# A change to a kernel

A Trainium2 kernel in raw Bass for eight cores. Each change is traced through the code before it is run; then its result is given, and at the end why.

## The inputs

From the reference program:

~~~python
D_MODEL = 2048
BATCH = 4
SEQ = 4096
DEPTH = 1
CONV_WIDTH = D_MODEL // 2
CONV_KERNEL = 31
ATTN_WIDTH = D_MODEL - CONV_WIDTH
N_HEADS = 16
HEAD_DIM = ATTN_WIDTH // N_HEADS
MIX_WIDTH = CONV_WIDTH + ATTN_WIDTH
DILATED_PATTERNS = ((128, 1), (512, 4), (2048, 16))
SPLITS = (CONV_WIDTH, CONV_WIDTH, CONV_WIDTH, ATTN_WIDTH, ATTN_WIDTH, ATTN_WIDTH, ATTN_WIDTH)
IN_WIDTH = sum(SPLITS)
SPLIT_POINTS = tuple(int(i) for i in np.cumsum(SPLITS)[:-1])
RMS_EPS = 1e-6
LN_EPS = 1e-5
MASK_VALUE = -1e30
def setup_inputs(seed: int = 0) -> dict:
    key = jax.random.key(seed)
    ks = jax.random.split(key, 13)
    f32 = jnp.float32
    nrm = lambda k, shape, scale: jax.random.normal(k, shape, f32) * scale
    return {
        "x": nrm(ks[0], (BATCH, SEQ, D_MODEL), 1.0),
        "norm_g": 1.0 + nrm(ks[1], (DEPTH, D_MODEL), 0.02),
        "w_in": nrm(ks[2], (DEPTH, D_MODEL, IN_WIDTH), D_MODEL ** -0.5),
        "conv_w": nrm(ks[3], (DEPTH, CONV_KERNEL, CONV_WIDTH), CONV_KERNEL ** -0.5),
        "conv_b": nrm(ks[4], (DEPTH, CONV_WIDTH), 0.01),
        "conv_norm_g": 1.0 + nrm(ks[5], (DEPTH, CONV_WIDTH), 0.02),
        "conv_norm_b": nrm(ks[6], (DEPTH, CONV_WIDTH), 0.01),
        "conv_pw_w": nrm(ks[7], (DEPTH, CONV_WIDTH, CONV_WIDTH), CONV_WIDTH ** -0.5),
        "conv_pw_b": nrm(ks[8], (DEPTH, CONV_WIDTH), 0.01),
        "q_norm_g": 1.0 + nrm(ks[9], (DEPTH, HEAD_DIM), 0.02),
        "k_norm_g": 1.0 + nrm(ks[10], (DEPTH, HEAD_DIM), 0.02),
        "w_out": nrm(ks[11], (DEPTH, MIX_WIDTH, D_MODEL), MIX_WIDTH ** -0.5),
    }
~~~

## The kernel

This version passes the check below. Parts that the changes do not touch are left out, as marked.

~~~python
import numpy as np
import ml_dtypes
from contextlib import ExitStack
import concourse.bass as bass
import concourse.mybir as mybir
from concourse.bass_utils import run_bass_kernel_spmd
F32 = mybir.dt.float32
BF16 = mybir.dt.bfloat16
ALU = mybir.AluOpType
AF = mybir.ActivationFunctionType
D = 2048
S = 4096
NB = 4
TPC = 2048
TB = 1024
IN_W = 7168
COL = dict(val=0, glu=1024, gate=2048, q=3072, k=4096, v=5120, bg=6144)
RMS_EPS = 1e-6
LN_EPS = 1e-5
SB_BASE = 16512
SB_END = 229344
NVT = 45
def by_place(ap):
    return ap.rearrange("p (r j) -> p r j", r=16)
def in_time(ap):
    return ap.rearrange("p (r j) -> p j r", r=16)
def by_time(ap):
    return ap.rearrange("p (j r) -> p r j", r=16)
def sl(start, count, step=1):
    return slice(start, start + (count - 1) * step + 1, step)
class Signal:
    def __init__(self, sem, step, known):
        self.sem, self.step, self.known = sem, step, known
        self.n, self.values = 0, {}
    def tick(self, *key):
        self.n += self.step
        self.values[key] = self.n
        return self.sem, self.step
    def at(self, *key):
        return self.sem, self.known.get(key, 1)
    def now(self):
        return self.sem, self.n
class Signals:
    def __init__(self, nc, es, known):
        self.nc, self.es, self.known, self.all = nc, es, known, {}
    def make(self, name, step=1):
        s = Signal(self.es.enter_context(self.nc.semaphore(name)), step, self.known.get(name, {}))
        self.all[name] = s
        return s
    def table(self):
        return {n: s.values for n, s in self.all.items()}
class Psum:
    def __init__(self, sg, known):
        self.full_sem = [sg.make(f"psum_full{u}").sem for u in range(12)]
        self.free_sem = [sg.make(f"psum_free{u}").sem for u in range(12)]
        self.before, self.place, self.known = [None] * 8, {}, known
        self.uses = [0] * 12
    def take(self, key, unit):
        banks = (unit,) if unit < 8 else (2 * unit - 16, 2 * unit - 15)
        held = {self.before[b] for b in banks if self.before[b]}
        self.uses[unit] += 1
        self.place[key] = (unit, self.uses[unit])
        for b in banks:
            self.before[b] = self.place[key]
        return [(self.free_sem[u], n) for u, n in sorted(held)]
    def unit(self, key):
        return (self.place.get(key) or self.known[key])[0]
    def filled(self, key):
        return self.full_sem[self.unit(key)], 1
    def freed(self, key):
        return self.free_sem[self.unit(key)], 1
    def full(self, key):
        unit, n = self.known.get(key, (8, 1))
        return self.full_sem[unit], n
    def done(self, key):
        unit, n = self.known.get(key, (8, 1))
        return self.free_sem[unit], n
class Mem:
    def __init__(self, nc):
        self.nc, self.n = nc, 0
    def at(self, name, shape, dt, off):
        self.n += 1
        size = int(np.prod(shape[1:])) * (2 if dt == BF16 else 4)
        end = off + (size + 31) // 32 * 32
        assert end <= SB_END, (name, end)
        return self.nc.alloc_sbuf_tensor_at(f"{name}_{self.n}", list(shape), dt, offset=off), end
def build_once(known, known_units):
    nc = bass.Bass("TRN2", target_bir_lowering=False)
    dt_in = lambda name, shape, dt=F32: nc.dram_tensor(name, list(shape), dt, kind="ExternalInput").ap()
    xe = dt_in("xe", [2 * TPC, D])
    gb = dt_in("gb", [128, D])
    w_in = dt_in("w_in", [D, IN_W])
    taps_d = dt_in("taps", [128, 8, 144])
    vecq_d = dt_in("vecq", [128, 3, 32])
    pwb_d = dt_in("pwb", [128, 8])
    qkg_d = dt_in("qkg", [128, 2])
    pw_d = dt_in("pw", [1024, 1024])
    w_out = dt_in("w_out", [D, D])
    flag_d = dt_in("flag", [128, 1])
    masks_d = dt_in("masks", [128, 4, 1024], BF16)
    ident_d = dt_in("ident", [128, 128], BF16)
    onesbd_d = dt_in("onesbd", [128, 128], BF16)
    onesq_d = dt_in("onesq", [128, 128], BF16)
    identq_d = dt_in("identq", [128, 32], BF16)
    out_d = nc.dram_tensor("out", [TPC, D], F32, kind="ExternalOutput").ap()
    kT_s = nc.dram_tensor("kT_s", [8, 128, 2 * TPC], BF16, kind="Internal").ap()
    v_s = nc.dram_tensor("v_s", [2 * TPC, 8, 132], BF16, kind="Internal").ap()
    h_s = nc.dram_tensor("h_s", [128, 16, TB], BF16, kind="Internal").ap()
    u_s = nc.dram_tensor("u_s", [2, 4, 32, 4, 264], BF16, kind="Internal").ap()
    sw_s = nc.dram_tensor("sw_s", [2, 4, 32, 4, 256], BF16, kind="Internal").ap()
    d_s = nc.dram_tensor("d_s", [4, 1, TB], F32, kind="Internal").ap()
    es = ExitStack()
    sg = Signals(nc, es, known)
    P = Psum(sg, known_units)
    mem = Mem(nc)
    pos = SB_BASE
    def keep(name, shape, dt):
        nonlocal pos
        t, pos = mem.at(name, shape, dt, pos)
        return t
    hTA = keep("hT", [128, 16, TB], BF16)
    wbuf, wpw = [], []
    for i in range(3):
        wpw.append(mem.at(f"wbufpw{i}", [128, 8, 1024], BF16, pos)[0])
        wbuf.append(keep(f"wbuf{i}", [128, 16, 512], BF16))
    hTB = mem.at("hTB", [128, 16, TB], BF16, pos)[0]
    mixT = keep("mixT", [128, 16, TB], BF16)
    ident = keep("ident", [128, 128], BF16)
    onesbd = keep("onesbd", [128, 128], BF16)
    onesq = keep("onesq", [128, 128], BF16)
    identq = keep("identq", [128, 32], BF16)
    taps = keep("taps", [128, 8, 144], BF16)
    vecq = keep("vecq", [128, 3, 32], F32)
    vec05 = keep("vec05", [128, 2, 32], F32)
    vec025 = keep("vec025", [128, 2, 32], F32)
    pwb05 = keep("pwb05", [128, 8], F32)
    qkg = keep("qkg", [128, 2], F32)
    flag = keep("flag", [128, 1], F32)
    u_tail = keep("u_tail", [128, 8, 4, 8], BF16)
    arena = pos
# ... lines 141 to 144 left out
    def region(specs, start):
        out, p = {}, start
        for name, count, shape, dt in specs:
            ts = []
            for i in range(count):
                t, p = mem.at(name + (str(i) if count > 1 else ""), shape, dt, p)
                ts.append(t)
            out[name] = ts if count > 1 else ts[0]
        return out, p
    NORM_SPEC = [("xt", 3, [128, D], F32), ("xn", 2, [128, D], BF16), ("gbt", 1, [128, D], F32), ("ss", 2, [128, 1], F32),
                 ("rs", 2, [128, 1], F32)]
    KV_SPEC = [("vnat", 1, [128, 8, 8, 2, 66], BF16), ("ksq", 2, [128, TB], BF16), ("kln", 2, [128, TB], F32),
# ... lines 157 to 160 left out
    cvy, py = region([("y", 1, [128, 32, 256], F32)], arena)
    y = cvy["y"]
    gth, pe_ = mem.at("gth", [128, TB], F32, py)
    cvb, pc = region([("ybf", 2, [128, 4, 256], BF16), ("ysq", 2, [128, 4, 256], BF16), ("th", 1, [128, TB], F32),
                      ("ubf", 2, [128, 4, 264], BF16), ("us", 2, [128, 4, 264], BF16), ("wt", 2, [128, 144, 32], BF16)], pe_)
    lnb, pl = region([("th2", 2, [128, 4, 256], F32), ("vp", 2, [128, 4, 256], F32), ("mean", 1, [128, 256], F32),
                      ("tmp", 1, [128, 256], F32), ("rstd", 1, [128, 256], F32), ("swb", 2, [128, 4, 256], BF16),
                      ("swT", 1, [128, 8, TB], BF16)], pe_)
    qb, pq = region([("qsq", 2, [128, TB], BF16), ("qln", 1, [128, TB], F32)], pl)
    assert max(pc, pq) <= SB_END - 8192
# ... lines 171 to 175 left out
    atb.update(atb2)
    assert pa <= SB_END - 8192
    PP = [nc.alloc_psum_tensor(f"PP{i}", [128, 1024], F32) for i in range(4)]
    PPb = [t.bitcast(BF16) for t in PP]
    def bank(b):
        return PP[b // 2][:, (b % 2) * 512:(b % 2) * 512 + 512]
    def bank_bf(b):
        return PPb[b // 2][:, (b % 2) * 1024:(b % 2) * 1024 + 1024].rearrange("p (c t) -> p c t", c=8)
    def pair(key):
        return PP[P.unit(key) - 8]
    consts_in = sg.make("consts_in", 16)
    vec05_made = sg.make("vec05_made")
    masks_in = sg.make("masks_in", 16)
    kv_w_in = [sg.make(f"kv_w_in{i}", 16) for i in range(4)]
    w_in_slot = [sg.make(f"w_in{i}", 16) for i in range(3)]
    x_in = [sg.make(f"x_in{i}", 16) for i in range(3)]
    gb_in = sg.make("gb_in", 16)
    s0_ss = sg.make("s0_ss")
    s0_ln = sg.make("s0_ln")
    s0_rs = sg.make("s0_rs")
    s0_xn = sg.make("s0_xn")
    ones_set = sg.make("ones_set")
    ksq_made = sg.make("ksq_made")
    kexp_made = sg.make("kexp_made")
    k_stored = [sg.make(f"k_stored{i}", 16) for i in range(2)]
    v_stored = sg.make("v_stored", 16)
    h_stored = sg.make("h_stored", 16)
    h_in = sg.make("h_in", 16)
    htail_made = sg.make("htail_made")
    u_made = sg.make("u_made")
    u_stored = sg.make("u_stored", 16)
    u_in = [sg.make(f"u_in{i}", 16) for i in range(2)]
    wt_made = sg.make("wt_made")
    taps_in = sg.make("taps_in", 16)
    taps_made = sg.make("taps_made")
    ybf_made = sg.make("ybf_made")
    ysq_made = sg.make("ysq_made")
    stat_added = sg.make("stat_added")
    var_made = sg.make("var_made")
    rstd_ln = sg.make("rstd_ln")
    rstd_made = sg.make("rstd_made")
    y_centred = sg.make("y_centred")
    y_scaled = sg.make("y_scaled")
    th2_made = sg.make("th2_made")
    vp_made = sg.make("vp_made")
    sw_stored = sg.make("sw_stored", 16)
    sw_in = sg.make("sw_in", 16)
    swish_made = sg.make("swish_made")
    gth_made = sg.make("gth_made")
    k_in = [sg.make(f"k_in{i}", 16) for i in range(2)]
    vt_in = [sg.make(f"vt_in{i}", 16) for i in range(2)]
    qsq_made = sg.make("qsq_made")
    qexp_made = sg.make("qexp_made")
    gate_tanh = sg.make("gate_tanh")
    mask_made = sg.make("mask_made")
    pv_made = sg.make("pv_made")
    den_in = sg.make("den_in", 16)
    rden_made = sg.make("rden_made")
    den_out = sg.make("den_out", 16)
    inv_in = sg.make("inv_in", 16)
    scale_made = sg.make("scale_made")
    mixb_made = sg.make("mixb_made")
    xr_in = [sg.make(f"xr_in{i}", 16) for i in range(3)]
    ot_made = sg.make("ot_made")
    ot_out = [sg.make(f"ot_out{i}", 16) for i in range(2)]
    loads = []
    for b in (2, 3):
        loads += [("conv", b, "val", 0), ("conv", b, "glu", 0), ("conv", b, "val", 1), ("conv", b, "glu", 1)]
        loads += [("conv", b, "gate", 0), ("conv", b, "gate", 1), ("attn", b, "q", 0), ("attn", b, "q", 1)]
        loads += [("conv", b, "pw", 0), ("attn", b, "bg", 0), ("attn", b, "bg", 1)]
        loads += [("out", b, "out", i) for i in range(4)]
    order = {k: n for n, k in enumerate(loads)}
    def weight(stage, blk, kind, i=0):
        n = order[stage, blk, kind, i]
        return (wpw if kind == "pw" else wbuf)[n % 3], w_in_slot[n % 3].at(n), n
    ORDER = (0, 1, 3, 2)
    HOF = {0: hTB, 1: hTA, 3: hTB, 2: hTA}
    def norm_sp(e):
        for n in range(32):
# ... lines 255 to 257 left out
            for h in range(2):
                rows = sl(blk * TB + 2 * tt + h, 64, 16)
                e.dma_start(out=nb["xt"][n % 3][64 * h:64 * h + 64, :], in_=xe[rows, :]
                            ).then_inc(*(x_in[n % 3].tick(n) if h else x_in[n % 3].tick(n, 0)))
            if n == 0:
                e.dma_start(out=nb["gbt"][:], in_=gb).then_inc(*gb_in.tick())
            if n >= 2:
                yield
    def norm_act(e):
        for it in range(34):
# ... lines 268 to 277 left out
            if it < 32:
# ... lines 279 to 282 left out
                e.activation(out=nb["xn"][i][:], in_=nb["xt"][it % 3][:], func=AF.Square,
                             accum_out=nb["ss"][i][:]).then_inc(*s0_ss.tick(it))
                e.wait_ge(*s0_ss.now())
                e.activation(out=nb["rs"][i][:], in_=nb["ss"][i][:], func=AF.Ln, bias=RMS_EPS,
                             scale=1.0 / D).then_inc(*s0_ln.tick(it))
                e.wait_ge(*s0_ln.now())
                e.activation(out=nb["rs"][i][:], in_=nb["rs"][i][:], func=AF.Exp, scale=-0.5).then_inc(*s0_rs.tick(it))
            yield
    def norm_dve(e):
        e.wait_ge(*gb_in.at())
        for it in range(34):
# ... lines 294 to 310 left out
        for it in range(34):
# ... lines 312 to 324 left out
    def norm_steps(bg, i, slot):
        if i == 0:
            count = 1 if slot < 15 else 0
        else:
            count = slot % 2 if i < 3 else 0
        for _ in range(count):
            next(bg, None)
    def kv_pe(e, i, bg):
        blk = ORDER[i]
        H = HOF[blk]
# ... lines 335 to 337 left out
        for tt in range(8):
            e.wait_ge(*P.done(("tr", 8 * i + tt, 0)))
            e.wait_ge(*P.done(("tr", 8 * i + tt, 1)))
            for cb in range(2):
                if i == 0 and tt == 0:
                    e.wait_ge(*kv_w_in[cb].at())
                key, b = ("v", blk, cb, tt), (2 * tt + cb) % 6
# ... lines 345 to 351 left out
        def proj(hp, half):
            key = ("k", blk, hp)
            if half == 0:
                if i == 0 and hp % 4 == 0:
                    e.wait_ge(*kv_w_in[2 + hp // 4].at())
                for s in P.take(key, 8 + hp % 2):
                    e.wait_ge(*s)
            for c in range(16):
                m = e.matmul(pair(key)[:, half * 512:half * 512 + 512], lhsT=wkv[2 + hp // 4][:, c, (hp % 4) * 128:(hp % 4) * 128 + 128],
                             rhs=H[:, c, half * 512:half * 512 + 512], start=(c == 0), stop=(c == 15))
            if half == 1:
                m.then_inc(*P.filled(key))
# ... lines 364 to 379 left out
    def kv_act(e, i, bg):
        blk = ORDER[i]
# ... lines 382 to 395 left out
        for hp in range(8):
# ... lines 397 to 403 left out
            if hp >= 2:
                e.wait_ge(*P.done(("k", blk, hp - 2)))
            elif i:
                e.wait_ge(*P.done(("k", ORDER[i - 1], hp + 6)))
            e.activation(out=kvb["kln"][j][:].rearrange("p (j r) -> p j r", r=16), in_=in_time(pair(kn)[:]), func=AF.Ln,
# ... lines 409 to 411 left out
    def kv_dve(e, i, bg):
        blk = ORDER[i]
        vnat = kvb["vnat"]
        ones_v = vnat[:].rearrange("p t g h e -> p (t g h) e")[:, :, 64:66]
        if i == 0:
            e.memset(ones_v, 1.0).then_inc(*ones_set.tick(0, 0))
            e.wait_ge(*ones_set.now())
            e.tensor_scalar(out=ones_v, in0=ones_v, scalar1=flag[:, 0:1], scalar2=None, op0=ALU.mult).then_inc(*ones_set.tick(0))
            for _ in range(3):
                next(bg)
        for tt in range(8):
            norm_steps(bg, i, tt)
            if tt == 0 and i:
                e.wait_ge(*v_stored.at(ORDER[i - 1]))
            if tt == 0 and i == 2:
                e.memset(ones_v, 1.0).then_inc(*ones_set.tick(2))
            key = ("v", blk, 1, tt)
# ... lines 429 to 431 left out
        for hp in range(8):
# ... lines 433 to 435 left out
            if hp >= 2:
                e.wait_ge(*k_stored[j].at(blk, hp - 2))
            elif i:
                e.wait_ge(*k_stored[j].at(ORDER[i - 1], hp + 6))
            e.scalar_tensor_tensor(out=kvb["kTo"][j][:].rearrange("p (j r) -> p j r", r=16), in0=in_time(pair(key)[:]),
# ... lines 441 to 447 left out
    def kv_sp(e, i, bg):
        blk = ORDER[i]
# ... lines 450 to 452 left out
        for tt in range(8):
            norm_steps(bg, i, tt)
            if i == 2:
                for half in range(2):
                    e.wait_ge(*P.done(("tr", 23, half)))
                e.dma_start(out=h_s[:, 2 * tt:2 * tt + 2], in_=hTB[:, 2 * tt:2 * tt + 2]
                            ).then_inc(*(h_stored.tick() if tt == 7 else h_stored.tick(tt)))
        for cb in range(2):
            e.wait_ge(*P.done(("v", blk, cb, 7)))
            e.wait_ge(*P.done(("v", blk, cb, 6)))
            e.wait_ge(*P.done(("v", blk, cb, 5)))
        for h in range(2):
            e.dma_start(out=v_s[blk * TB:(blk + 1) * TB].rearrange("(j t h) g e -> h j t (g e)", h=2, t=8)[h],
                        in_=kvb["vnat"][64 * h:64 * h + 64].rearrange("p t g h e -> p t (g h e)")
                        ).then_inc(*(v_stored.tick(blk) if h else v_stored.tick(blk, 0)))
        for hp in range(8):
            norm_steps(bg, i, 8 + hp)
            e.wait_ge(*P.done(("k", blk, hp)))
            e.dma_start(out=kT_s[hp, :, blk * TB:(blk + 1) * TB],
                        in_=kvb["kTo"][hp % 2][:]).then_inc(*k_stored[hp % 2].tick(blk, hp))
    def of_phase(ap, q):
        return ap.rearrange("p (s q j) -> p q j s", q=4, j=64)[:, q]
    def by_steps(ap):
        return ap.rearrange("p (j s) -> p s j", s=4)
    def conv_pe(e, blk):
        def proj(kind, c, u):
            wb, w_ok, n = weight("conv", blk, kind, c // 4)
            e.wait_ge(*w_ok)
            key = (kind, blk, c)
            for s in P.take(key, u):
                e.wait_ge(*s)
            for half in range(2):
                for ck in range(16):
                    m = e.matmul(pair(key)[:, half * 512:half * 512 + 512], lhsT=wb[:, ck, (c % 4) * 128:(c % 4) * 128 + 128],
                                 rhs=hTA[:, ck, half * 512:half * 512 + 512], start=(ck == 0), stop=(ck == 15))
            m.then_inc(*P.filled(key))
            w_last[n] = key
        def halo(wi):
            for kind, name, b in (("hv", "val", 4), ("hg", "glu", 5)):
                wb, w_ok, n = weight("conv", blk, name, wi)
                e.wait_ge(*w_ok)
                key = (kind, wi)
                for s in P.take(key, b):
                    e.wait_ge(*s)
                for j in range(4):
                    for ck in range(16):
                        m = e.matmul(bank(b)[:, 32 * j:32 * j + 32], lhsT=wb[:, ck, j * 128:(j + 1) * 128],
                                     rhs=htail[:, ck, :], start=(ck == 0), stop=(ck == 15))
                m.then_inc(*P.filled(key))
        def conv(c):
            key = ("cv", blk, c)
            for s in P.take(key, 10):
                e.wait_ge(*s)
            e.wait_ge(*u_in[c % 2].at(blk, c))
            e.wait_ge(*wt_made.at(blk, c))
            wt = cvb["wt"][c % 2][:].rearrange("k (x p) c -> k x (p c)", p=4)
            for g in range(4):
                for d in range(9):
                    m = e.matmul(pair(key)[:, 256 * g:256 * g + 256], lhsT=wt[:, 9 * g + d, :],
                                 rhs=cvb["us"][c % 2][:, g, 8 - d:264 - d], start=(d == 0), stop=(d == 8))
            m.then_inc(*P.filled(key))
        def stats(c):
            for kind, tile, ok, b in (("S", "ybf", ybf_made, 6), ("Q", "ysq", ysq_made, 7)):
                if c == 0:
                    for s in P.take((kind, blk), b):
                        e.wait_ge(*s)
                e.wait_ge(*ok.at(blk, c))
                for g in range(4):
                    m = e.matmul(bank(b)[:, 0:256], lhsT=onesq[:], rhs=cvb[tile][c % 2][:, g, :],
                                 start=(c == 0 and g == 0), stop=(c == 7 and g == 3))
                if c == 7:
                    m.then_inc(*P.filled((kind, blk)))
            if c < 7:
                m.then_inc(*stat_added.tick(blk, c))
        if blk == 2:
            e.wait_ge(*htail_made.at())
            halo(0)
        else:
            e.wait_ge(*h_in.at())
        for c in range(8):
            if blk == 2 and c == 4:
                halo(1)
            proj("val", c, 8)
            if c >= 5:
                proj("gate", c - 5, 10)
            proj("glu", c, 9)
            if c:
                conv(c - 1)
            if c >= 2:
                stats(c - 2)
        proj("gate", 3, 8)
        stats(6)
        proj("gate", 4, 9)
        conv(7)
        proj("gate", 5, 8)
        stats(7)
        proj("gate", 6, 9)
        proj("gate", 7, 10)
    def pw_pe(e, blk):
        wb, w_ok, n = weight("conv", blk, "pw")
        e.wait_ge(*w_ok)
        e.wait_ge(*sw_in.at(blk, 7))
        for co in range(8):
            key = ("pw", blk, co)
            for s in P.take(key, 10 + co % 2):
                e.wait_ge(*s)
            for half in range(2):
                for ci in range(8):
                    m = e.matmul(pair(key)[:, half * 512:half * 512 + 512], lhsT=wb[:, ci, co * 128:(co + 1) * 128],
                                 rhs=lnb["swT"][:, ci, half * 512:half * 512 + 512], start=(ci == 0), stop=(ci == 7))
            m.then_inc(*P.filled(key))
            w_last[n] = key
    def conv_act(e, blk):
        if blk == 2:
            e.wait_ge(*v_stored.at(2))
            e.wait_ge(*k_stored[0].at(2, 6))
            e.wait_ge(*k_stored[1].at(2, 7))
        else:
            e.wait_ge(*mixb_made.at(2, 7, 1))
        def squares(c):
            e.wait_ge(*P.done(("cv", blk, c)))
            if c >= 2:
                e.wait_ge(*stat_added.at(blk, c - 2))
            e.copy(out=cvb["ybf"][c % 2][:], in_=y[:, 4 * c:4 * c + 4, :]).then_inc(*ybf_made.tick(blk, c))
            e.activation(out=cvb["ysq"][c % 2][:], in_=y[:, 4 * c:4 * c + 4, :], func=AF.Square).then_inc(*ysq_made.tick(blk, c))
        def gate(c):
            e.wait_ge(*P.full(("gate", blk, c)))
            if c:
                e.wait_ge(*P.done(("gate", blk, c - 1)))
            e.activation(out=gth[:], in_=pair(("gate", blk, c))[:], func=AF.Tanh, scale=0.5).then_inc(*gth_made.tick(blk, c))
        for c in range(8):
            if c >= 5:
                gate(c - 5)
            if c:
                e.wait_ge(*u_made.at(blk, c - 1))
            if blk == 2 and c % 4 == 0:
                wi = c // 4
                e.wait_ge(*P.full(("hg", wi)))
                e.activation(out=cvb["th"][:, 0:128], in_=bank(5)[:, 0:128], func=AF.Tanh, scale=0.5).then_inc(*P.freed(("hg", wi)))
                e.wait_ge(*P.done(("hv", wi)))
            e.wait_ge(*P.full(("glu", blk, c)))
            e.activation(out=cvb["th"][:], in_=pair(("glu", blk, c))[:], func=AF.Tanh,
                         scale=0.5).then_inc(*P.freed(("glu", blk, c)))
            if c:
# ... lines 597 to 601 left out
        e.wait_ge(*P.done(("Q", blk)))
        e.activation(out=lnb["rstd"][:], in_=lnb["tmp"][:], func=AF.Ln, bias=LN_EPS).then_inc(*rstd_ln.tick(blk))
        e.wait_ge(*rstd_ln.now())
        e.activation(out=lnb["rstd"][:], in_=lnb["rstd"][:], func=AF.Exp, scale=-0.5).then_inc(*rstd_made.tick(blk))
        for c in range(8):
            i = c % 2
# ... lines 608 to 610 left out
            for g in range(4):
                n = 4 * c + g
                m = e.activation(out=lnb["th2"][i][:, g, :], in_=y[:, n, :], func=AF.Tanh, scale=vec05[:, 0, n:n + 1],
                                 bias=vec05[:, 1, n:n + 1])
            m.then_inc(*th2_made.tick(blk, c))
            for g in range(4):
                n = 4 * c + g
                m = e.activation(out=lnb["vp"][i][:, g, :], in_=y[:, n, :], func=AF.Identity, scale=vec025[:, 0, n:n + 1],
                                 bias=vec025[:, 1, n:n + 1])
            m.then_inc(*vp_made.tick(blk, c))
# ... lines 621 to 624 left out
    def conv_dve(e, blk):
# ... lines 626 to 629 left out
        def tap_weights(c):
            if c >= 2:
                e.wait_ge(*P.full(("cv", blk, c - 2)))
            e.tensor_tensor(out=cvb["wt"][c % 2][:], in0=identq[:].unsqueeze(1).to_broadcast([128, 144, 32]),
                            in1=taps[:, c, :].unsqueeze(2).to_broadcast([128, 144, 32]), op=ALU.mult).then_inc(*wt_made.tick(blk, c))
        def taken(c):
            e.wait_ge(*P.full(("cv", blk, c)))
            e.tensor_tensor(out=y[:, 4 * c:4 * c + 4, :], in0=pair(("cv", blk, c))[:].rearrange("p (g j) -> p g j", g=4),
                            in1=vecq[:, 0, 4 * c:4 * c + 4].unsqueeze(2).to_broadcast([128, 4, 256]),
                            op=ALU.add).then_inc(*P.freed(("cv", blk, c)))
        if blk == 2:
            e.wait_ge(*taps_made.at())
        tap_weights(0)
        tap_weights(1)
        def gated(c):
            e.wait_ge(*gth_made.at(blk, c))
            e.scalar_tensor_tensor(out=mixT[:, c, :], in0=gth[:], scalar=1.0, in1=pair(("gate", blk, c))[:],
                                   op0=ALU.add, op1=ALU.mult).then_inc(*P.freed(("gate", blk, c)))
        for c in range(8):
            ub = cvb["ubf"][c % 2]
            if blk == 2 and c == 5:
                e.wait_ge(*h_stored.at())
            if c >= 5:
                gated(c - 5)
            if blk == 2 and c % 4 == 0:
                wi = c // 4
                e.wait_ge(*P.done(("hg", wi)))
                e.wait_ge(*P.full(("hv", wi)))
                e.scalar_tensor_tensor(out=u_tail[:, c:c + 4].rearrange("p c q i -> p (c q i)"), in0=cvb["th"][:, 0:128],
                                       scalar=1.0, in1=bank(4)[:, 0:128], op0=ALU.add, op1=ALU.mult).then_inc(*P.freed(("hv", wi)))
            if c >= 2:
                e.wait_ge(*u_stored.at(blk, c - 2))
            elif blk == 3:
                e.wait_ge(*u_stored.at(2, c + 6))
            if blk == 2:
                e.wait_ge(*P.done(("hv", c // 4)))
            else:
                e.wait_ge(*u_made.at(2, c))
            e.tensor_copy(out=ub[:, :, 0:8], in_=u_tail[:, c])
            e.wait_ge(*P.done(("glu", blk, c)))
            for q in range(4):
                m = e.scalar_tensor_tensor(out=ub[:, q, 8:264].rearrange("p (j s) -> p j s", s=4), in0=of_phase(cvb["th"][:], q),
                                           scalar=1.0, in1=of_phase(pair(("val", blk, c))[:], q), op0=ALU.add, op1=ALU.mult)
                if q == 2:
                    m.then_inc(*u_made.tick(blk, c, 0))
            m.then_inc(*P.freed(("val", blk, c)))
            e.wait_ge(*P.done(("val", blk, c)))
            e.tensor_copy(out=u_tail[:, c], in_=ub[:, :, 256:264]).then_inc(*u_made.tick(blk, c))
            if c == 1 and blk == 3:
                e.wait_ge(*ot_out[0].at(2, 30))
                e.wait_ge(*ot_out[1].at(2, 31))
            if c:
                taken(c - 1)
            if 1 <= c < 7:
                tap_weights(c + 1)
        gated(3)
        gated(4)
        taken(7)
        gated(5)
        mean, rstd, tmp = lnb["mean"], lnb["rstd"], lnb["tmp"]
        e.wait_ge(*P.full(("S", blk)))
        e.wait_ge(*P.full(("Q", blk)))
        e.tensor_scalar(out=mean[:], in0=bank(6)[:, 0:256], scalar1=1.0 / 1024, scalar2=None,
                        op0=ALU.mult).then_inc(*P.freed(("S", blk)))
        e.wait_ge(*P.done(("S", blk)))
        e.tensor_tensor(out=tmp[:], in0=mean[:], in1=mean[:], op=ALU.mult).then_inc(*var_made.tick(blk))
        e.wait_ge(*var_made.now())
        e.scalar_tensor_tensor(out=tmp[:], in0=bank(7)[:, 0:256], scalar=1.0 / 1024, in1=tmp[:], op0=ALU.mult,
                               op1=ALU.subtract).then_inc(*P.freed(("Q", blk)))
        def each(ap):
            return ap[:].unsqueeze(1).to_broadcast([128, 4, 256])
        def scaled(c):
            yc = y[:, 4 * c:4 * c + 4, :]
            e.tensor_tensor(out=yc, in0=yc, in1=each(mean), op=ALU.subtract).then_inc(*y_centred.tick(blk, c))
            e.wait_ge(*y_centred.now())
            if c == 0:
                e.wait_ge(*rstd_made.at(blk))
            e.tensor_tensor(out=yc, in0=yc, in1=each(rstd), op=ALU.mult).then_inc(*y_scaled.tick(blk, c))
        scaled(0)
        for c in range(8):
            i = c % 2
            if c < 7:
                scaled(c + 1)
            e.wait_ge(*vp_made.at(blk, c))
            e.wait_ge(*th2_made.at(blk, c))
            if c >= 2:
                e.wait_ge(*sw_stored.at(blk, c - 2))
            e.scalar_tensor_tensor(out=lnb["swb"][i][:], in0=lnb["th2"][i][:], scalar=1.0, in1=lnb["vp"][i][:], op0=ALU.add,
                                   op1=ALU.mult).then_inc(*swish_made.tick(blk, c))
            if c in (1, 3):
                gated(6 + c // 2)
            if c >= 5:
                q_dve(e, blk, c - 5)
    def pw_dve(e, blk):
        for c in range(8):
            e.wait_ge(*P.done(("gate", blk, c)))
        for co in range(8):
            key = ("pw", blk, co)
            e.wait_ge(*P.full(key))
            for q in range(4):
                out = mixT[:, co, :].rearrange("p (s q j) -> p q s j", q=4, j=64)[:, q]
                m = e.scalar_tensor_tensor(out=out, in0=by_steps(pair(key)[:, 256 * q:256 * q + 256]), scalar=pwb05[:, co:co + 1],
                                           in1=out, op0=ALU.add, op1=ALU.mult)
            m.then_inc(*P.freed(key))
    def conv_sp(e, blk):
        for c in range(8):
            us = cvb["us"][c % 2]
            e.wait_ge(*u_made.at(blk, c))
            if c >= 2:
                e.wait_ge(*u_in[c % 2].at(blk, c - 2))
            elif blk == 3:
                e.wait_ge(*u_in[c % 2].at(2, c + 6))
            e.dma_start(out=u_s[c % 2].rearrange("g c q j -> (g c) q j"), in_=cvb["ubf"][c % 2][:]).then_inc(*u_stored.tick(blk, c))
            e.wait_ge(*u_stored.now())
            if c >= 2:
                e.wait_ge(*P.full(("cv", blk, c - 2)))
            for q in range(4):
                e.dma_start(out=us[32 * q:32 * q + 32], in_=u_s[c % 2, :, :, q, :].rearrange("g c j -> c g j")
                            ).then_inc(*(u_in[c % 2].tick(blk, c) if q == 3 else u_in[c % 2].tick(blk, c, q)))
        for c in range(8):
            e.wait_ge(*swish_made.at(blk, c))
            if c >= 2:
                e.wait_ge(*sw_in.at(blk, c - 2))
            elif blk == 3:
                e.wait_ge(*sw_in.at(2, c + 6))
            e.dma_start(out=sw_s[c % 2].rearrange("q c g j -> (q c) g j"), in_=lnb["swb"][c % 2][:]).then_inc(*sw_stored.tick(blk, c))
            e.wait_ge(*sw_stored.now())
            for g in range(4):
                e.dma_start(out=lnb["swT"][32 * g:32 * g + 32, c, :].rearrange("p (q j) -> p q j", q=4),
                            in_=sw_s[c % 2, :, :, g, :].rearrange("q c j -> c q j")
                            ).then_inc(*(sw_in.tick(blk, c) if g == 3 else sw_in.tick(blk, c, g)))
    def q_pe(e, blk):
        def proj(hp, half):
            wb, w_ok, n = weight("attn", blk, "q", hp // 4)
            key = ("q", blk, hp)
            if half == 0:
                e.wait_ge(*w_ok)
                for s in P.take(key, 8 + hp % 2):
                    e.wait_ge(*s)
            for c in range(16):
                m = e.matmul(pair(key)[:, half * 512:half * 512 + 512], lhsT=wb[:, c, (hp % 4) * 128:(hp % 4) * 128 + 128],
                             rhs=hTA[:, c, half * 512:half * 512 + 512], start=(c == 0), stop=(c == 15))
            if half == 1:
                m.then_inc(*P.filled(key))
                w_last[n] = key
        proj(0, 0)
        proj(0, 1)
        for hp in range(8):
            if hp < 7:
                proj(hp + 1, 0)
            key = ("qn", blk, hp)
            for s in P.take(key, 10):
                e.wait_ge(*s)
            e.wait_ge(*qsq_made.at(blk, hp))
            for half in range(2):
                m = e.matmul(pair(key)[:, half * 512:half * 512 + 512], lhsT=onesbd[:],
                             rhs=qb["qsq"][hp % 2][:, half * 512:half * 512 + 512], start=True, stop=True)
            m.then_inc(*P.filled(key))
            if hp < 7:
                proj(hp + 1, 1)
    def q_act(e, blk, hp):
        key, qn, i = ("q", blk, hp), ("qn", blk, hp), hp % 2
        e.wait_ge(*P.full(key))
        if hp >= 2:
            e.wait_ge(*P.full(("qn", blk, hp - 2)))
        e.activation(out=qb["qsq"][i][:], in_=pair(key)[:], func=AF.Square).then_inc(*qsq_made.tick(blk, hp))
        e.wait_ge(*P.full(qn))
        if hp:
            e.wait_ge(*P.done(("q", blk, hp - 1)))
        e.activation(out=qb["qln"][:], in_=pair(qn)[:], func=AF.Ln, bias=RMS_EPS, scale=1.0 / 64).then_inc(*P.freed(qn))
        e.wait_ge(*P.done(qn))
        e.activation(out=qb["qln"][:], in_=qb["qln"][:], func=AF.Exp, scale=-0.5).then_inc(*qexp_made.tick(blk, hp))
    def q_dve(e, blk, hp):
        key = ("q", blk, hp)
        e.wait_ge(*qexp_made.at(blk, hp))
        e.scalar_tensor_tensor(out=mixT[:, 8 + hp, :], in0=pair(key)[:], scalar=qkg[:, 0:1], in1=qb["qln"][:],
                               op0=ALU.mult, op1=ALU.mult).then_inc(*P.freed(key))
    NSTEP = 48
    LAG = 2
    def step_of(k):
        return k // 6, k % 6 // 3, (2, 1, 0)[k % 3]
    def queries(ap, c):
        return ap.rearrange("p (s c v j) -> p c s v j", s=4, c=2, v=2)[:, c]
    def sums(ap):
        return ap.rearrange("p (s v j) -> p s v j", s=4, v=2)
    def units(c, pat):
        every = slice(0, 4)
# ... lines 817 to 828 left out
    def attn_pe(e, blk):
        def scores(k):
# ... lines 831 to 836 left out
            if k == 0:
                e.wait_ge(*P.done(("q", blk, 6)))
                e.wait_ge(*P.done(("q", blk, 7)))
            last = [None, None]
            for at in units(c, pat):
                col, n, k0, step, _, ss, vs, js = at
                for h in range(2):
                    hb = 64 * h
                    last[h] = e.matmul(pair(("s", blk, k, h))[:, col:col + n],
                                       lhsT=atb["kTw"][hp % 2][hb:hb + 64, sl(k0, 128, step)],
                                       rhs=queries(mixT[hb:hb + 64, 8 + hp, :], c)[:, ss, vs, js], start=True, stop=True)
            for h in range(2):
                last[h].then_inc(*P.filled(("s", blk, k, h)))
        def values(k):
            hp, c, pat = step_of(k)
            if k % 6 == 0:
                e.wait_ge(*vt_in[hp % 2].at(blk, hp))
            for h in range(2):
# ... lines 855 to 860 left out
                for u, at in enumerate(todo):
                    col, n, _, _, tile, ss, vs, js = at
                    m = e.matmul(sums(bank(4 + h))[:, ss, vs, js],
                                 lhsT=atb["vt"][hp % 2][:, tile, 2 * h:2 * h + 128],
                                 rhs=atb["pt"][(2 * k + h) % 6][:, col:col + n],
                                 start=(pat == 2 and u == 0), stop=(pat == 0 and u == len(todo) - 1), skip_group_check=True)
                m.then_inc(*(P.filled(key) if pat == 0 else pv_made.tick(blk, k, h)))
        def gate(k):
            hp, part = k // 6, k % 6
# ... lines 870 to 889 left out
    def acc_of(hp, h):
        return atb["acc"][hp % 2 * 2 + h]
    def half_of(ap, c):
        return ap.rearrange("p (s c x) -> p c s x", s=4, c=2)[:, c]
    def attn_act(e, blk):
        e.wait_ge(*P.done(("pw", blk, 6)))
        e.wait_ge(*P.done(("pw", blk, 7)))
        for k in range(NSTEP + LAG):
            for h in range(2):
                if k < NSTEP:
                    key = ("s", blk, k, h)
                    e.wait_ge(*P.full(key))
                    if k >= 3:
                        hp, c, pat = step_of(k - 3)
                        e.wait_ge(*(P.full(("o", blk, hp, h, c)) if pat == 0 else pv_made.at(blk, k - 3, h)))
                    e.activation(out=atb["pt"][(2 * k + h) % 6][:], in_=pair(key)[:], func=AF.Exp,
                                 scale=0.125).then_inc(*P.freed(key))
                if h == 0 and k >= LAG and (k - LAG) % 3 == 2:
                    hp, c, _ = step_of(k - LAG)
                    key = ("o", blk, hp, 0, c)
# ... lines 910 to 912 left out
                    e.copy(out=half_of(acc_of(hp, 0)[:], c), in_=bank(4).rearrange("p (s x) -> p s x", s=4)).then_inc(*P.freed(key))
            if k % 3 == 0 and k:
                hp, half = (k - 3) // 6, (k - 3) % 6 // 3
                key = ("bg", blk, hp, half)
# ... lines 917 to 921 left out
    def attn_dve(e, blk):
        if blk == 2:
            e.wait_ge(*masks_in.at())
        for k in range(NSTEP + LAG + 8):
            for h in range(2):
                if k < NSTEP:
# ... lines 928 to 930 left out
                    e.tensor_tensor(out=p[:], in0=p[:], in1=masks[:, (2 + c, 1, 0)[pat], :],
                                    op=ALU.mult).then_inc(*mask_made.tick(blk, k, h))
                if h == 0 and LAG <= k < NSTEP + LAG and (k - LAG) % 3 == 2:
                    hp, c, _ = step_of(k - LAG)
                    key = ("o", blk, hp, 1, c)
# ... lines 936 to 944 left out
            if k >= 15 and k % 6 == 3:
# ... lines 946 to 948 left out
                e.scalar_tensor_tensor(out=inv[:], in0=atb["sgb"][hp % 2][:], scalar=0.5, in1=inv[:], op0=ALU.mult,
                                       op1=ALU.mult).then_inc(*scale_made.tick(blk, hp))
                e.wait_ge(*scale_made.now())
                for h in range(2):
                    rows = slice(64 * h, 64 * h + 64)
# ... lines 954 to 961 left out
    def attn_sp(e, blk):
        e0 = blk * TB
        lo = e0 - 2 * TB
        def load_k(hp):
            e.dma_start(out=atb["kTw"][hp % 2][:], in_=kT_s[hp, :, lo:e0 + TB]).then_inc(*k_in[hp % 2].tick(blk, hp))
# ... lines 967 to 991 left out
        for hp in range(8):
            i = hp % 2
            for h in range(2):
                e.wait_ge(*P.done(("o", blk, hp, h, 1)))
                row = 64 - h
                e.dma_start(out=atb["den"][i][:, h, :], in_=acc_of(hp, h)[row:row + 1, :].rearrange("o (p x) -> o p x", x=8)
                            ).then_inc(*(den_in.tick(blk, hp) if h else den_in.tick(blk, hp, 0)))
            if hp + 2 < 8:
                load_k(hp + 2)
# ... lines 1001 to 1005 left out
            if hp:
                e.wait_ge(*mixb_made.at(blk, hp - 1, 1))
            e.wait_ge(*den_out.now())
            for h in range(2):
                e.dma_start(out=atb["inv"][64 * h:64 * h + 64, :], in_=d_s[2 * i + h].partition_broadcast(64)
                            ).then_inc(*(inv_in.tick(blk, hp) if h else inv_in.tick(blk, hp, 0)))
            if hp + 2 < 8:
                load_v(hp + 2, 1)
# ... lines 1014 to 1037 left out
    def out_dve(e, blk):
        for n in range(32):
            key = ("out", blk, n)
            e.wait_ge(*xr_in[n % 3].at(blk, n))
            if n >= 2:
                e.wait_ge(*ot_out[n % 2].at(blk, n - 2))
            e.wait_ge(*P.full(key))
            e.tensor_tensor(out=otb["ot"][n % 2][:], in0=bank(n % 6), in1=otb["xr"][n % 3][:],
                            op=ALU.add).then_inc(*P.freed(key))
    def out_sp(e, blk):
        def load(n):
            if n >= 3:
                e.wait_ge(*P.done(("out", blk, n - 3)))
            for h in range(2):
                rows = sl(blk * TB + 2 * (n % 8) + h, 64, 16)
                key = (blk, n) if h else (blk, n, 0)
                e.dma_start(out=otb["xr"][n % 3][64 * h:64 * h + 64, :],
                            in_=xe[rows, n // 8 * 512:n // 8 * 512 + 512]).then_inc(*xr_in[n % 3].tick(*key))
# ... lines 1056 to 1059 left out
        if blk == 2:
            e.wait_ge(*P.full(("bg", 2, 7, 1)))
            for half in range(2):
                e.dma_start(out=hTA[:, 8 * half:8 * half + 8], in_=h_s[:, 8 * half:8 * half + 8]
                            ).then_inc(*(h_in.tick() if half else h_in.tick(0)))
        for n in range(32):
            if n + 1 < 32:
# ... lines 1067 to 1074 left out
    with es, nc.Block() as block:
        @block.tensor
        def _(e):
            e.wait_ge(*vec05_made.at())
            norm = norm_pe(e)
            for i in range(4):
                kv_pe(e, i, norm)
            for blk in (2, 3):
                conv_pe(e, blk)
                q_pe(e, blk)
                pw_pe(e, blk)
                attn_pe(e, blk)
                out_pe(e, blk)
        @block.scalar
        def _(e):
            for n, (dst, src) in enumerate(((ident, ident_d), (onesbd, onesbd_d), (onesq, onesq_d), (identq, identq_d),
                                            (vecq, vecq_d), (pwb05, pwb_d), (qkg, qkg_d), (flag, flag_d))):
                e.dma_start(out=dst[:], in_=src).then_inc(*(consts_in.tick() if n == 7 else consts_in.tick(n)))
            norm = norm_act(e)
            for i in range(4):
# ... lines 1095 to 1102 left out
        def _(e):
# ... lines 1104 to 1106 left out
            e.tensor_scalar(out=vec05[:], in0=vecq[:, 1:3, :], scalar1=0.5, scalar2=None, op0=ALU.mult).then_inc(*vec05_made.tick())
            e.wait_ge(*vec05_made.now())
            norm = norm_dve(e)
            for i in range(4):
# ... lines 1111 to 1145 left out
        def _(e):
            norm = norm_sp(e)
            next(norm)
            for i in range(4):
                kv_sp(e, i, norm)
            for blk in (2, 3):
                conv_sp(e, blk)
                attn_sp(e, blk)
                out_sp(e, blk)
            e.wait_ge(*ot_out[0].now())
            e.wait_ge(*ot_out[1].now())
    return nc, sg.table(), P.place
def build_program():
    _, known, units = build_once({}, {})
    return build_once(known, units)[0]
def _masks():
# ... lines 1162 to 1176 left out
    for c in range(2):
        places = np.array([4 * (u // 2) + 2 * c + u % 2 for u in range(8)])
        r8, j8 = np.repeat(places, 8)[None, :], np.tile(np.arange(8), 8)[None, :]
        r16, j16 = np.repeat(places, 16)[None, :], np.tile(np.arange(16), 8)[None, :]
# ... lines 1181 to 1185 left out
def _taps(w):
    a = np.zeros((4, 32, 8, 4, 9, 4), np.float32)
    wg = w.reshape(31, 8, 4, 32)
    for q in range(4):
        for d in range(9):
            for p in range(4):
                k = 30 - (4 * d + p - q)
                if 0 <= k <= 30:
                    a[q, :, :, :, d, p] = wg[k].transpose(2, 0, 1)
    return np.ascontiguousarray(a.reshape(128, 8, 144))
def _consts():
    bf = ml_dtypes.bfloat16
    onesbd = np.zeros((128, 128), np.float32)
    onesbd[:64, :64] = 1
    onesbd[64:, 64:] = 1
    return dict(masks=_masks().astype(bf), ident=np.eye(128, dtype=np.float32).astype(bf),
                onesbd=onesbd.astype(bf), onesq=np.kron(np.eye(4, dtype=np.float32), np.ones((32, 32), np.float32)).astype(bf),
                identq=np.tile(np.eye(32, dtype=np.float32), (4, 1)).astype(bf))
def kernel(x, norm_g, w_in, conv_w, conv_b, conv_norm_g, conv_norm_b, conv_pw_w, conv_pw_b,
# ... lines 1205 to 1207 left out
    cq = lambda v: np.tile(f(v)[0].reshape(32, 32).T, (4, 1))
    cm = lambda v: np.ascontiguousarray(f(v)[0].reshape(8, 128).T)
    shared = dict(
# ... lines 1211 to 1215 left out
        qkg=np.ascontiguousarray(np.stack([np.tile(f(q_norm_g)[0], 2), np.tile(f(k_norm_g)[0], 2)], axis=1)),
# ... lines 1217 to 1237 left out
~~~

## The check

Each version is built for the chip and then run in the instruction-level simulator with its race detector on. The run must end, and the outputs must be finite and agree with the reference within bounds. A version can fail by a data race, a semaphore race, a deadlock, NaN or inf, wrong values, a read of memory that it has not written, or a refusal by the build. The simulator fills memory that was never written with NaN and refuses most reads of bytes that still belong to an earlier tile.

## Change 1, to the kernel above

~~~diff
--- before.py
+++ after.py
@@ -106,8 +106,6 @@
     kT_s = nc.dram_tensor("kT_s", [8, 128, 2 * TPC], BF16, kind="Internal").ap()
     v_s = nc.dram_tensor("v_s", [2 * TPC, 8, 132], BF16, kind="Internal").ap()
     h_s = nc.dram_tensor("h_s", [128, 16, TB], BF16, kind="Internal").ap()
-    u_s = nc.dram_tensor("u_s", [2, 4, 32, 4, 264], BF16, kind="Internal").ap()
-    sw_s = nc.dram_tensor("sw_s", [2, 4, 32, 4, 256], BF16, kind="Internal").ap()
     d_s = nc.dram_tensor("d_s", [4, 1, TB], F32, kind="Internal").ap()
     es = ExitStack()
     sg = Signals(nc, es, known)
@@ -203,7 +201,6 @@
     h_in = sg.make("h_in", 16)
     htail_made = sg.make("htail_made")
     u_made = sg.make("u_made")
-    u_stored = sg.make("u_stored", 16)
     u_in = [sg.make(f"u_in{i}", 16) for i in range(2)]
     wt_made = sg.make("wt_made")
     taps_in = sg.make("taps_in", 16)
@@ -218,8 +215,7 @@
     y_scaled = sg.make("y_scaled")
     th2_made = sg.make("th2_made")
     vp_made = sg.make("vp_made")
-    sw_stored = sg.make("sw_stored", 16)
-    sw_in = sg.make("sw_in", 16)
+    sw_in = [sg.make(f"sw_in{i}", 16) for i in range(2)]
     swish_made = sg.make("swish_made")
     gth_made = sg.make("gth_made")
     k_in = [sg.make(f"k_in{i}", 16) for i in range(2)]
@@ -551,7 +547,8 @@
     def pw_pe(e, blk):
         wb, w_ok, n = weight("conv", blk, "pw")
         e.wait_ge(*w_ok)
-        e.wait_ge(*sw_in.at(blk, 7))
+        e.wait_ge(*sw_in[0].at(blk, 6))
+        e.wait_ge(*sw_in[1].at(blk, 7))
         for co in range(8):
             key = ("pw", blk, co)
             for s in P.take(key, 10 + co % 2):
@@ -658,9 +655,9 @@
                 e.scalar_tensor_tensor(out=u_tail[:, c:c + 4].rearrange("p c q i -> p (c q i)"), in0=cvb["th"][:, 0:128],
                                        scalar=1.0, in1=bank(4)[:, 0:128], op0=ALU.add, op1=ALU.mult).then_inc(*P.freed(("hv", wi)))
             if c >= 2:
-                e.wait_ge(*u_stored.at(blk, c - 2))
+                e.wait_ge(*u_in[c % 2].at(blk, c - 2))
             elif blk == 3:
-                e.wait_ge(*u_stored.at(2, c + 6))
+                e.wait_ge(*u_in[c % 2].at(2, c + 6))
             if blk == 2:
                 e.wait_ge(*P.done(("hv", c // 4)))
             else:
@@ -713,7 +710,7 @@
             e.wait_ge(*vp_made.at(blk, c))
             e.wait_ge(*th2_made.at(blk, c))
             if c >= 2:
-                e.wait_ge(*sw_stored.at(blk, c - 2))
+                e.wait_ge(*sw_in[i].at(blk, c - 2))
             e.scalar_tensor_tensor(out=lnb["swb"][i][:], in0=lnb["th2"][i][:], scalar=1.0, in1=lnb["vp"][i][:], op0=ALU.add,
                                    op1=ALU.mult).then_inc(*swish_made.tick(blk, c))
             if c in (1, 3):
@@ -736,28 +733,20 @@
             us = cvb["us"][c % 2]
             e.wait_ge(*u_made.at(blk, c))
             if c >= 2:
-                e.wait_ge(*u_in[c % 2].at(blk, c - 2))
-            elif blk == 3:
-                e.wait_ge(*u_in[c % 2].at(2, c + 6))
-            e.dma_start(out=u_s[c % 2].rearrange("g c q j -> (g c) q j"), in_=cvb["ubf"][c % 2][:]).then_inc(*u_stored.tick(blk, c))
-            e.wait_ge(*u_stored.now())
-            if c >= 2:
                 e.wait_ge(*P.full(("cv", blk, c - 2)))
-            for q in range(4):
-                e.dma_start(out=us[32 * q:32 * q + 32], in_=u_s[c % 2, :, :, q, :].rearrange("g c j -> c g j")
-                            ).then_inc(*(u_in[c % 2].tick(blk, c) if q == 3 else u_in[c % 2].tick(blk, c, q)))
+            for g in range(4):
+                for q in range(4):
+                    last = g == 3 and q == 3
+                    e.dma_start(out=us[32 * q:32 * q + 32, g, :], in_=cvb["ubf"][c % 2][32 * g:32 * g + 32, q, :]
+                                ).then_inc(*(u_in[c % 2].tick(blk, c) if last else u_in[c % 2].tick(blk, c, g, q)))
         for c in range(8):
             e.wait_ge(*swish_made.at(blk, c))
-            if c >= 2:
-                e.wait_ge(*sw_in.at(blk, c - 2))
-            elif blk == 3:
-                e.wait_ge(*sw_in.at(2, c + 6))
-            e.dma_start(out=sw_s[c % 2].rearrange("q c g j -> (q c) g j"), in_=lnb["swb"][c % 2][:]).then_inc(*sw_stored.tick(blk, c))
-            e.wait_ge(*sw_stored.now())
             for g in range(4):
-                e.dma_start(out=lnb["swT"][32 * g:32 * g + 32, c, :].rearrange("p (q j) -> p q j", q=4),
-                            in_=sw_s[c % 2, :, :, g, :].rearrange("q c j -> c q j")
-                            ).then_inc(*(sw_in.tick(blk, c) if g == 3 else sw_in.tick(blk, c, g)))
+                for q in range(4):
+                    last = g == 3 and q == 3
+                    e.dma_start(out=lnb["swT"][32 * g:32 * g + 32, c, 256 * q:256 * q + 256],
+                                in_=lnb["swb"][c % 2][32 * q:32 * q + 32, g, :]
+                                ).then_inc(*(sw_in[c % 2].tick(blk, c) if last else sw_in[c % 2].tick(blk, c, g, q)))
     def q_pe(e, blk):
         def proj(hp, half):
             wb, w_ok, n = weight("attn", blk, "q", hp // 4)
~~~

### Trace

1. The hunks in order.
 - `u_s` and `sw_s` (DRAM scratch) go. Semaphore `u_stored` goes.
 - `sw_stored` and the single `sw_in` go. `sw_in` becomes two semaphores, `sw_in0` and `sw_in1`.
 - `pw_pe` waits on `sw_in[0].at(blk, 6)` and `sw_in[1].at(blk, 7)`.
 - `conv_dve` guards `ubf` with `u_in[c % 2]` and `swb` with `sw_in[i]`.
 - `conv_sp` replaces store and reload by 16 SBUF to SBUF DMAs per `c`, for `us` and for `swT`. Four SP waits of the old loops disappear besides the two `.now()` waits.

2. Do the new copies move the same elements? Old first half: `u_s[c % 2].rearrange("g c q j -> (g c) q j")` takes partition 32g+c of `ubf`, then `us[32 * q:32 * q + 32]` reads `u_s[..., q, :]` as `c g j`. So us[32q+c, g, j] = ubf[32g+c, q, j]. New: `us[32q:32q+32, g, :]` from `ubf[32g:32g+32, q, :]`, both [32, 264]. For g=1, q=2: us partitions 64..95, group 1, from ubf partitions 32..63, phase 2. That agrees. Old second half: swT[32g+c, chunk, 256q+j] = swb[32q+c, g, j]. New: `swT[32g:32g+32, c, 256q:256q+256]` from `swb[32q:32q+32, g, :]`, both [32, 256]. The same mapping, and the 16 (g, q) pairs cover all 128 partitions and all columns.

3. Are the operands legal? Each side steps partitions in dim 0 only and runs contiguously (528 or 512 bytes) in the last dim, inside its row. The dtype is BF16 on both sides, so SP casts nothing. PSUM is not touched. The Trainium skill's DMA page requires partitions to come from dim 0 on the SBUF side; both sides meet that.

4. Semaphore counts. Each `c` ticks `u_in[c % 2]` 16 times by 16, that is 256. Block 2: c=0 gives u_in[0]=256, c=2 512, c=4 768, c=6 1024; block 3 ends at 2048. The keyed value `(blk, c)` is taken at the last of 16 (`last = g == 3 and q == 3`), so every wait is for the whole batch. The DMA page warns that DMAs sharing a semaphore make intermediate values meaningless. No wait uses an intermediate value. Can a later batch fill an earlier wait's count? Batch c+2 is issued only after `P.full(("cv", blk, c))`, and `conv(c)` waited `u_in[c % 2].at(blk, c)` at its full value first. Batches therefore do not overlap on one semaphore.

5. Block boundary for `u_in`, where the SP wait `u_in[c % 2].at(2, c + 6)` was deleted. Block 3, c=0: SP waits `u_made.at(3, 0)`. DVE ticks that after its own `e.wait_ge(*u_in[c % 2].at(2, c + 6))`, value 1024 on slot 0. So the first increment towards 1280 follows the 1024 being met. As for `us` still being read by conv(2, 6) or conv(2, 7): `taken(6)` and `taken(7)` on DVE waited `P.full(cv)` for both, well before u_made(3, 0). Ordered.

6. Is `ubf` safe against overwrite while its DMAs read it? DVE at c=2 waits u_in[0] ≥ 256 before `tensor_copy(out=ub[:, :, 0:8], ...)`; at c=5, u_in[1].at(blk, 3) = 512; at c=7, u_in[1].at(blk, 5) = 768. Since a full batch means all 16 transfers landed, the reads are over too.

7. Could that stronger DVE wait form a cycle? At c=5 DVE needs u_in for c=3, whose SP issue needs u_made(3) and full(cv, 1). DVE had already run `taken(3)` at the end of its trip c=4, which waited full(cv, 3), and that follows u_in(3). The wait is already satisfied on arrival. At c=2 it needs u_in(0), likewise covered by `taken(0)` in trip 1. No new cycle.

8. Are the aliased bytes still protected? `lnb` starts at `pe_` like `cvb`. Offsets from `pe_`: ybf and ysq to 8192, th to 12288, ubf to 16512, us to 20736, wt to 39168. Against these: th2 to 8192, vp to 16384, mean 17408, tmp 18432, rstd 19456, swb 23552, swT 39936. So vp covers ubf, and mean, tmp, rstd and swb cover us. DVE writes mean after `taken(7)`, hence after both u_in slots are complete. ACT's rstd, th2 and vp come after `P.done(("Q", blk))`, which DVE signals later still. swT over wt is written after swish_made, also behind `taken(7)`. Closed.

9. The sw side. DVE at c=2 waits sw_in[0] ≥ 256 before rewriting `swb[0]`; the last trip, c=7, waits sw_in[1].at(blk, 5) = 768. SP issues batch c after `swish_made.at(blk, c)`, which for c ≥ 2 is behind DVE's wait on batch c-2. So per-slot batches stay serial. Does SP need anything from ACT or PE to reach batch c-2? Only swish_made(c-2), already ticked, and its finished u loop, whose last need is full(cv, 5). `q_dve` from c=5 leans on `q_act`, PE and ACT, none of which waits on sw_in before `pw_pe`. No cycle is seen.

10. `pw_pe`: does it see all eight chunks? Slot 0 at 1024 means c=0, 2, 4, 6 all landed; slot 1 at 1024 means 1, 3, 5, 7. Both waits precede the first matmul on `swT`.

11. Block 3 for sw: the deleted SP wait `sw_in.at(2, c + 6)`. `pw_dve` in block 2 waited `P.full(("pw", 2, co))`, which PE fires after both sw_in waits. swish_made(3, 0) comes later on DVE. So swb reuse at c=0, 1, which carries no DVE wait, is ordered, and sw_in is past 1024 for every waiter on it before new increments.

12. What did SP lose on leaving `conv_sp`? Formerly it had waited sw_stored for c=7, so swb's reads were over; now batches 6 and 7 may be in flight when `attn_sp` begins. Could an early load land on swb, at arena+56320 to 60416? The `atb` layout and lines 967 to 991 are left out. The old code also left the swT writes of c=7 unwaited by SP, so any load over swT needed a wait elsewhere; a buffer touching only swb cannot be excluded from print. This remains open, not a finding.

13. Names. `u_stored`, `sw_stored` and the bare `sw_in.at` appear in no printed line after the change; the hidden parts of `conv_act` and `conv_dve` cannot be read for them. `sw_in0` and `sw_in1` do not clash with `w_in0`. The semaphore count falls by one.

14. Weighing. The mapping, counts, reuse and cross-block orders all close on printed lines. The riskiest new access is the DMA read of `ubf` directly into `us`, closed by `e.wait_ge(*u_in[c % 2].at(blk, c - 2))` on DVE. The residue is a possible race of an early attention load with swb, resting on unseen lines. The forecast is a pass.

Verdict before the run: it passes the check (chance of passing: 86 in 100).

### Result

The version passed the check. It also gave the right result on a Trainium2 chip.

## Why change 1 passed

A near version failed with a semaphore race:

~~~text
SemaphoreRace: DVE (I-14570) waits for semaphore $167 sw_in >= 256, which can be met by SP (I-16253) (incremented it to 16), SP (I-16254) (incremented it to 32), SP (I-16255) (incremented it to 48), SP (I-16256) (incremented it to 64), SP (I-16257) (incremented it to 80), SP (I-16258) (incremented it to 96), SP (I-16259) (incremented it to 112), SP (I-16260) (incremented it to 128), SP (I-16261) (incremented it to 144), SP (I-16262) (incremented it to 160), SP (I-16263) (incremented it to 176), SP (I-16264) (incremented it to 192), SP (I-16265) (incremented it to 208), SP (I-16266) (incremented it to 224), SP (I-16267) (incremented it to 240), SP (I-16268) (incremented it to 256) and also by [cut]
~~~

From that version to this one:

~~~diff
--- before.py
+++ after.py
@@ -216,5 +216,5 @@
     th2_made = sg.make("th2_made")
     vp_made = sg.make("vp_made")
-    sw_in = sg.make("sw_in", 16)
+    sw_in = [sg.make(f"sw_in{i}", 16) for i in range(2)]
     swish_made = sg.make("swish_made")
     gth_made = sg.make("gth_made")
@@ -548,5 +548,6 @@
         wb, w_ok, n = weight("conv", blk, "pw")
         e.wait_ge(*w_ok)
-        e.wait_ge(*sw_in.at(blk, 7))
+        e.wait_ge(*sw_in[0].at(blk, 6))
+        e.wait_ge(*sw_in[1].at(blk, 7))
         for co in range(8):
             key = ("pw", blk, co)
@@ -710,5 +711,5 @@
             e.wait_ge(*th2_made.at(blk, c))
             if c >= 2:
-                e.wait_ge(*sw_in.at(blk, c - 2))
+                e.wait_ge(*sw_in[i].at(blk, c - 2))
             e.scalar_tensor_tensor(out=lnb["swb"][i][:], in0=lnb["th2"][i][:], scalar=1.0, in1=lnb["vp"][i][:], op0=ALU.add,
                                    op1=ALU.mult).then_inc(*swish_made.tick(blk, c))
@@ -746,5 +747,5 @@
                     e.dma_start(out=lnb["swT"][32 * g:32 * g + 32, c, 256 * q:256 * q + 256],
                                 in_=lnb["swb"][c % 2][32 * q:32 * q + 32, g, :]
-                                ).then_inc(*(sw_in.tick(blk, c) if last else sw_in.tick(blk, c, g, q)))
+                                ).then_inc(*(sw_in[c % 2].tick(blk, c) if last else sw_in[c % 2].tick(blk, c, g, q)))
     def q_pe(e, blk):
         def proj(hp, half):
~~~

The place most easily broken is the DVE guard before `swb` is rewritten. At c=2 it waits until batch 0 has landed, while SP may already have issued batch 1, since `swish_made` for c=1 is ticked before that wait. In the near version both batches raise one `sw_in`. Its message shows DVE waiting for `sw_in >= 256`: sixteen SP increments of batch 0 reach 256, "and also by" others, cut from the print. By the code they can only be those of batch 1, since batch 2 is issued after a `swish_made` that DVE ticks behind this wait. A mixture of both batches could meet the count with batch 0 still reading `swb[0]`.

Here the line `sw_in[c % 2].tick(blk, c)` splits the count, and DVE waits `sw_in[i].at(blk, c - 2)`. Slot 0 then gains only even batches. Batch c+2 on a slot is issued after `swish_made.at(blk, c)` for that later c, which DVE ticks only after its wait for batch c. So 256 on `sw_in0` can only mean batch 0. `pw_pe` here then waits on both slots, at (blk, 6) and (blk, 7).

The rule comes from the message, and the DMA page of the Trainium skill states the same: one semaphore per in-flight slot, not one per stream. `u_in` was already split by `c % 2`.

The trace in hindsight. The forecast was right. Steps 4 and 9 decided it: batches on one slot stay serial. Step 9 gives the order that the near version lacked; step 4 gives it for `u_in`.

Step 8 is false in "So vp covers ubf": its offsets are right, but `vp` ends at 16384 and `ubf` at 16512, and `mean` covers the last 128 bytes of `ubf`. Its order after `taken(7)` still covers them.

Step 12's figure stands: `y` takes 32768 bytes and `gth` 4096, so `pe_` is arena+36864 and `swb` lies at arena+56320 to 60416. The doubt it left on hidden lines is settled by the pass. Step 13's hidden names are settled too.

To carry over. When a staging hop is removed and a buffer's reuse now waits on the completion semaphore of double-buffered DMAs, check whether the next batch can be issued ordered neither after that wait nor after the increments that it counts; if it can, give each buffer slot its own semaphore, or make the issuing engine wait for the earlier batch before it issues the next. With a semaphore per slot, a consumer of all batches can wait on each slot.
